# A change to a kernel

A Trainium2 kernel in raw Bass. Each change is traced through the code before it is run; then its result is given, and at the end why.

## The inputs

From the reference program:

~~~python
D_MODEL = 1024
BATCH = 1
SEQ = 512
DEPTH = 2
CHUNK = 64
N_MIXERS = 4
RMS_EPS = 1e-6
A_HEADS = 16
A_HEAD_DIM = D_MODEL // A_HEADS
A_WIDTH = A_HEADS * A_HEAD_DIM
A_LEFT_CHUNKS = 8
A_BAND = (A_LEFT_CHUNKS + 1) * CHUNK
A_MAX_REL = 256
A_REL_SIZE = (CHUNK - 1) + A_MAX_REL + 1
SG_FF = 6 * D_MODEL
SG_HALF = SG_FF // 2
SG_GROUPS = 8
SG_WINDOW = 128
GLA_HEADS = 4
GLA_KEY_WIDTH = D_MODEL // 2
GLA_VALUE_WIDTH = D_MODEL
GLA_DK = GLA_KEY_WIDTH // GLA_HEADS
GLA_DV = GLA_VALUE_WIDTH // GLA_HEADS
GLA_GATE_RANK = 16
GLA_TAU = 16.0
GLA_IN_WIDTH = 2 * GLA_KEY_WIDTH + 2 * GLA_VALUE_WIDTH + GLA_GATE_RANK
SB_HEADS = 16
SB_HEAD_DIM = D_MODEL // SB_HEADS
SB_WIDTH = SB_HEADS * SB_HEAD_DIM
SB_BLOCK = 128
FFN_HIDDEN = 4 * D_MODEL
DEPTH_2 = 1
ATTN_WIDTH = 512
N_HEADS = 8
HEAD_DIM = 64
N_KV_GROUPS = 2
HEADS_PER_GROUP = N_HEADS // N_KV_GROUPS
KV_WIDTH = N_KV_GROUPS * HEAD_DIM
CMP_LEN = 32
CMP_STRIDE = 16
CMP_HIDDEN = 256
SEL_BLOCK = 64
SEL_TOPN = 16
def setup_inputs(seed=0):
    out = dict(first_inputs(seed))
    for name, value in second_inputs(seed + 1).items():
        if name != "x":
            out[name + "_2"] = value
    return out
def setup_inputs(seed=0):
    import zlib
    import numpy as np
    out = dict(_drawn_inputs(seed))
    spreads = {}
    factors = {'norm_mix': 3.529,
     'a_q_gain': 8.0,
     'a_k_gain': 8.0,
     'a_rel_bias': 3.118,
     'b_v_gain': 6.637,
     'b_b_s': 5.618,
     'b_ada_2': 8.0,
     'norm_g_2': 8.0,
     'q_norm_g_2': 8.0,
     'k_cmp_norm_g_2': 21.679,
     'k_slc_norm_g_2': 8.0,
     'k_win_norm_g_2': 8.0,
     'cmp_pos_k_2': 8.0,
     'cmp_pos_v_2': 8.0,
     'cmp_w1_k_2': 6.278,
     'cmp_w2_k_2': 6.613,
     'ssm_a_re_2': 64.0,
     'ssm_a_im_2': 64.0,
     'ssm_log_dt_2': 64.0,
     'ssm_b_re_2': 64.0,
     'ssm_b_im_2': 64.0,
     'ssm_c_re_2': 64.0,
     'ssm_c_im_2': 64.0,
     'glu_w_2': 3.521,
     'glu_b_2': 200.0}
    for name, (base, spread) in spreads.items():
        noise = np.random.default_rng([zlib.crc32(name.encode()), seed]).standard_normal(out[name].shape)
        drawn = base * np.exp(spread * noise) if base else spread * noise
        out[name] = __import__('jax').numpy.asarray(drawn.astype(out[name].dtype))
    for name, factor in factors.items():
        out[name] = (out[name] * factor).astype(out[name].dtype)
    return out
~~~

## The kernel

This version passes the check below. Parts that the changes do not touch are left out, as marked.

~~~python
import concourse.bass as bass
from concourse import mybir
from concourse.alu_op_type import AluOpType as ALU
from contextlib import ExitStack
import math
F32 = mybir.dt.float32
F32R = mybir.dt.float32r
ACT = mybir.ActivationFunctionType
AX = mybir.AxisListType
P = 128
T = 512
D = 1024
KT = D // P
TT = T // P
HT = T // 2
# ... lines 16 to 31 left out
S_HQ = S_FFN1 + N_FFN
S_HKV = S_HQ + 2
# ... lines 34 to 41 stand in the diff
ADA2_TILES = 24
N_ADA = 2 * ADA_TILES + ADA2_TILES
# ... lines 44 to 47 left out
A_HEADS, HD = 16, 64
SG_HALF, SG_GROUPS = 3072, 8
H_HEADS, H_GROUPS, N_BR = 8, 2, 3
CMP_N, CMP_PAD = 31, 32
G_ALL, CH, ST, L = 32, 16, 64, 8
NCH = T // L
GB = 8
# ... lines 55 to 60 left out
def program(nc, I, out, tab_d, tz_d):
    ctx = ExitStack()
    with ctx:
        sems = {}
        def sem(name):
            if name not in sems:
                sems[name] = ctx.enter_context(nc.semaphore(name))
            return sems[name]
        def sb(name, shape, dt=F32):
            return ctx.enter_context(nc.sbuf_tensor(name, shape, dt))
        ARENA = nc.sbuf_base + 31 & ~31
        placed = [0]
        def at(name, offset, shape, dt=F32):
            size = 4 * math.prod(shape[1:])
            assert ARENA + offset + size <= nc.sbuf_usable_end, (name, offset, size)
            return nc.alloc_sbuf_tensor_at(name, shape, dt, offset=ARENA + offset)
        def seq(name, shape, dt=F32):
            o = placed[0]
            placed[0] += 4 * math.prod(shape[1:]) + 31 & ~31
            return at(name, o, shape, dt)
        K = 1024
        placed[0] = 109 * K
# ... lines 83 to 94 left out
        ident = seq("ident", [P, P])
# ... lines 96 to 101 left out
        neg_max = seq("neg_max", [P, 8])
        row_sum = seq("row_sum", [P, 8])
        row_inv = seq("row_inv", [P, 8])
# ... lines 105 to 133 left out
        b_vm = at("b_vm", 90 * K, [P, T])
        za = at("za", 0, [P, 4, T])
# ... lines 136 to 147 stand in the diff
        h_qr = at("h_qr", 56 * K, [P, TT, 512])
        h_kn = at("h_kn", 64 * K, [P, TT, 256])
# ... lines 150 to 152 left out
        crT = at("crT", 72 * K, [P, 2, T])
        bl_hi = at("bl_hi", 76 * K, [P, 16, 2 * CMP_PAD], F32R)
# ... lines 155 to 167 stand in the diff
        kg_b = seq("kg_b", [P, 4, HD])
        wg = seq("wg", [P, KT, 24])
# ... lines 170 to 175 stand in the diff
        kcsq = seq("kcsq", [CMP_PAD, H_GROUPS, HD])
# ... lines 177 to 184 stand in the diff
        s5_tab = seq("s5_tab", [P, TAB_W])
        PAR = ["xr", "th", "kk", "r1", "sn", "cs", "h2", "nr", "d2", "fr", "fs", "t1", "t2", "t3", "er", "ei"]
        par = {x: seq("s5_" + x, [P, GB]) for x in PAR}
# ... lines 188 to 207 left out
        def tables(tile):
            cut = parts(tile, TAB)
            return {name: v if name == "r8" else v.rearrange("p (g n) -> p g n", g=GB) for name, v in cut.items()}
        s5_i = parts(s5_in, dict(ar=GB, ai=GB, dt=GB, Bo=GB * CH, Bx=GB * CH, Co=GB * CH, Cx=GB * CH, sgn=2))
        s5_i = {n: v.rearrange("p (g c) -> p g c", c=CH) if n[0] in "BC" else v for n, v in s5_i.items()}
# ... lines 213 to 219 stand in the diff
        v_b = at("v_b", 44 * K, [P, GB, NCH])
        v_c = at("v_c", 90 * K, [P, GB, NCH])
# ... lines 222 to 230 left out
        ps = [ctx.enter_context(nc.psum_tensor(f"ps{b}", [P, 512], F32)) for b in range(8)]
        block = ctx.enter_context(nc.Block())
        class Count:
# ... lines 234 to 238 left out
            def add(self, name, n=1):
                self.at[name] = self.at.get(name, 0) + n
                return self(name)
            def base(self, name):
# ... lines 243 to 252 left out
        def ps_of(c):
            return ps[c.base("bank") % 8]
        def wait(eng, name, value):
            if not isinstance(value, int) or value > 0:
# ... lines 257 to 263 stand in the diff
                self.starts, self.uses = starts, uses
            def use(self, s):
                return self.starts.index(s) if s in self.starts else None
            def copy(self, s):
# ... lines 268 to 276 stand in the diff
            for i in range(4):
                sp.dma_start(ada_first[:, q * i:q * (i + 1), :], I["ada"][q * i:q * (i + 1)].rearrange("k p d -> p k d"))\
# ... lines 279 to 294 left out
        def _(gp):
# ... lines 296 to 305 left out
            gp.wait_ge(sem("acc_free"), 4 + 4 * len(A_WALK))
# ... lines 307 to 333 left out
            gp.wait_ge(sem("slab_used"), S_FFN0)
            s5_tables(0)
            gp.wait_ge(sem("slab_used"), S_BV)
            gp.wait_ge(sem("s5_stored"), 16 * (L + 1) * 2)
            gp.dma_start(b_ws[:], I["b_ws"]).then_inc(sem("bws_in"), 16)
            gp.dma_start(b_bs[:], I["b_bs"][0:1].to_broadcast([P, SG_GROUPS, P])).then_inc(sem("bws_in"), 16)
            ada(64, 2 * ADA_TILES)
            gp.wait_ge(sem("slab_used"), S_FFN1)
            s5_tables(1)
            gp.wait_ge(sem("ada_used"), N_ADA)
            gp.wait_ge(sem("s5_stored"), 16 * (L + 1) * NBLK)
            small = [("h_cmask", h_cmask), ("h_flag", h_flag), ("cos", cos), ("sin", sin), ("qg_b", qg_b), ("kg_b", kg_b),
                     ("wg", wg), ("posT", posT), ("w2c", w2c), ("kcg_b", kcg_b), ("h_mask", h_mask), ("glu_b", glu_b)]
            for name, tile in small:
# ... lines 348 to 356 stand in the diff
                gp.dma_start(Tz[b % 2][:], tz_d[b]).then_inc(sem(f"tab_in{b % 2}"), 16)
        @block.tensor
        def _(pe):
            c = Count()
            mm = nc.tensor.matmul
            def bank(full=False):
                wait(pe, "acc_free", c("bank", -7))
                b = ps_of(c)
                c.add("bank")
                return b
# ... lines 367 to 371 left out
            def slab_t(x, nk=KT, tiles=2, ready=None, first=True, final=True, after=None, banks=None, n=T):
                s = c.base("slab") % 2
                wait(pe, "lo_done", c("slab", 1))
                for m in range(tiles):
                    b = banks[m] if banks else bank()
                    for k in range(nk):
                        if ready and m == 0:
                            pe.wait_ge(sem(ready[0]), c(ready[1], k + 1))
                        cols = slice((k * tiles + m) * P, (k * tiles + m + 1) * P)
                        last = three(b[:, 0:n], (w_hi[s][:, cols], w_lo[s][:, cols]), (x[0](k), x[1](k)),
                                     first and k == 0, final and k == nk - 1)
                    last.then_inc(sem("slab_used" if m == tiles - 1 else "acc_full"), 1)
                    if after:
                        after(m)
                if ready:
                    c.add(ready[1], nk)
                c.add("slab")
            def tile_of(hi, lo):
                return (lambda k: hi[:, k, :]), (lambda k: lo[:, k, :])
            H = tile_of(h_hi, h_lo)
            def panel_natural():
                bs = [bank() for _ in range(TT)]
                for half in range(2):
                    s = c.base("slab") % 2
                    wait(pe, "lo_done", c("slab", 1))
                    for t in range(TT):
                        ts = slice(t * P, (t + 1) * P)
# ... lines 399 to 410 left out
            def sums(half):
# ... lines 412 to 415 left out
                for t in range(2):
                    ts = slice(HT * half + t * P, HT * half + (t + 1) * P)
# ... lines 418 to 420 left out
            def spread(half):
                n, _, b = norm_banks[half]
                pe.wait_ge(sem("acc_free"), n)
# ... lines 424 to 434 left out
            def half_tiles(x, half, ready, beside):
                for j in range(2):
                    s = (c.base("slab") + j) % 2
                    wait(pe, "lo_done", c("slab", 1 + j))
                    for m in range(2):
                        b = bank()
                        for k in range(KT):
                            ready(k)
                            cols, ts = slice((k * 2 + m) * P, (k * 2 + m + 1) * P), slice(HT * half, HT * half + HT)
# ... lines 444 to 497 left out
            def transposes(src, signal, parts=P):
                b, col = bank(), 0
                for a in src:
                    w = a.shape[0]
                    last = nc.tensor.transpose(b[0:a.shape[-1], col:col + w], a, ident[0:w, 0:w])
                    col += w
                last.then_inc(sem(signal), 1)
# ... lines 505 to 536 left out
            def side(plan, s, pair):
                u = plan.use(s)
                if u is None:
                    return
                sl = c.base("slab") % 2
                if plan.slab(s):
                    wait(pe, "lo_done", c("slab", 1))
                wait(pe, "side_free", base[0])
                base[0] += 1
                for k in range(KT):
                    o, w, x, move = pair(u, k, sl)
                    last = three(o, w, x, k == 0, k == KT - 1, weights_move=move)
                last.then_inc(sem("slab_used" if u % plan.uses == plan.uses - 1 else "acc_full"), 1)
                if u % plan.uses == plan.uses - 1:
                    c.add("slab")
# ... lines 552 to 602 left out
            pe.wait_ge(sem("acc_free"), c("bank"))
            def score_a(u):
                h, it = u
# ... lines 606 to 609 left out
                    pe.wait_ge(sem("side_free"), 2 * TT)
# ... lines 611 to 652 left out
            transposes([gT[:, t * P:(t + 1) * P] for t in range(TT)], "gates_turned")
            slab_t(H)
# ... lines 655 to 665 stand in the diff
                for half in range(2):
                    s = c.base("slab") % 2
                    wait(pe, "lo_done", c("slab", 1))
# ... lines 669 to 674 left out
                def turn(m, kind=kind):
                    if m == 0:
                        pe.wait_ge(sem("hT_copied"), kind + 1)
# ... lines 678 to 712 stand in the diff
                    src = [uT[:, b, :].rearrange("p (n j) -> p j n", j=L)[:, 4 * part + j, :] for j in range(4)]
                else:
                    src = [U[:, g, :] for g in range(8)]
                col = 0
                for a in src:
                    w = a.shape[0]
# ... lines 719 to 726 stand in the diff
            def states(blk):
                t = tables(s5_t[blk % 2])
# ... lines 729 to 759 left out
        def _(act):
            c = Count()
            A = nc.scalar.activation
            def split():
                n = c.base("split")
                if c.reg is None and n >= N_SLABS:
                    return
                s = n % 2
                act.wait_ge(sem(f"raw_in{s}"), (c("split", -s) if c.reg is None else c("split", -s)) * 8 + 16)
                wait(act, "slab_used", c("split", -1))
                A(w_hi[s][:], w_raw[:, s, :], ACT.Copy).then_inc(sem("hi_done"), 1)
                c.add("split")
            def full(m, tiles=2):
# ... lines 773 to 779 left out
            def skip_t(tiles=2):
                split()
                c.add("full", tiles - 1)
                c.add("bank", tiles)
                c.add("slab")
# ... lines 785 to 803 left out
            def square(o, half):
                act.wait_ge(sem("acc_free"), c("bank"))
                i = o if half is None else o + 3 * half
                ts = slice(0, T) if half is None else slice(HT * half, HT * half + HT)
# ... lines 808 to 845 left out
            SHIFT = 0, 24, 48, 72, 96
# ... lines 847 to 853 left out
                        act.wait_ge(sem("acc_free"), c("bank"))
# ... lines 855 to 861 left out
            def side(plan, s, place):
                if plan.slab(s):
                    split()
                u = plan.copy(s)
                if u is not None:
                    if u % plan.uses == plan.uses - 1:
                        c.add("slab")
                        act.wait_ge(sem("slab_used"), c("slab"))
                    else:
                        act.wait_ge(sem("acc_full"), c.add("full"))
                    o = place(u)
                    A(o, ps[7][:, 0:o.shape[-1]], ACT.Copy).then_inc(sem("side_free"), 1)
            def u_copy(b, part):
                act.wait_ge(sem("u_full"), 3 * b + part + 1)
                if part < 2:
                    o = U[:, :, 64 * part:64 * part + 64].rearrange("n g (j c) -> n j g c", c=CH)
                    A(o, ps[7][0:NCH, :].rearrange("n (j g c) -> n j g c", j=4, g=8), ACT.Copy).then_inc(sem("side_free"), 1)
                else:
                    A(UT[:, GB * b:GB * b + GB, :], ps[7][:].rearrange("p (g n) -> p g n", n=NCH), ACT.Copy).then_inc(sem("side_free"), 1)
# ... lines 881 to 964 left out
            def high_half(g, behind):
                ts = slice(HT * (g // 4), HT * (g // 4) + HT)
                act.wait_ge(sem("acc_free"), c("bank", -behind))
                A(hid_hi[:, g % 4, ts], relu2[:, g % 2, 0:HT], ACT.Copy).then_inc(sem("hid_hi_done"), 1)
            def high(g, behind):
                act.wait_ge(sem("acc_free"), c("bank", -behind))
# ... lines 971 to 992 left out
                        act.wait_ge(sem("acc_free"), c("bank"))
# ... lines 994 to 1023 left out
                        act.wait_ge(sem("acc_free"), c("bank"))
# ... lines 1025 to 1037 left out
            A(rstd[:], stat[:], ACT.Sqrt, bias=eps[:], scale=1.0 / HD).then_inc(sem("h_std"), 1)
# ... lines 1039 to 1045 left out
            A(rstd[:, 0:16], stat[:, 0:16], ACT.Sqrt, bias=eps[:], scale=1.0 / HD).then_inc(sem("h_std"), 1)
            c.add("bank")
            skip_t()
            c.add("bank")
# ... lines 1050 to 1056 stand in the diff
                    c.add("slab")
                c.add("bank", 2)
                skip_t()
                act.wait_ge(sem("hdn_copied"), kind + 1)
# ... lines 1061 to 1077 stand in the diff
                    act.wait_ge(sem("y_mm"), 2 * blk + q + 1)
                    o = y_nat[blk // 2][:, blk % 2, :, 64 * q:64 * q + 64].rearrange("n i (g c) -> n g i c", c=CH)
                    A(o, ps_of(c)[0:NCH, :].rearrange("n (g i c) -> n g i c", g=4, i=L), ACT.Gelu_apprx_tanh).then_inc(sem("yn_gelu"), 1)
                    c.add("bank")
            for ct in range(4):
                act.wait_ge(sem("yt_done"), ct + 1)
                A(y_hi[:, ct, :], yT[:, ct, :], ACT.Copy).then_inc(sem("y_hi_done"), 1)
                c.add("bank")
            split()
            for m in range(4):
                b = full(m, 4)
                if m >= 2:
                    act.wait_ge(sem("acc_free"), c("bank", -2))
                A(sg_t[:, m % 2, :], b[:], ACT.Sigmoid, bias=glu_b[:, m:m + 1]).then_inc(sem("sg_done"), 1)
# ... lines 1092 to 1097 left out
        def _(dve):
            c = Count()
            V = nc.vector
            tt, ts_, stt, cp = V.tensor_tensor, V.tensor_scalar, V.scalar_tensor_tensor, V.tensor_copy
            def step(ins, *more):
                for i in (ins, *more):
                    i.then_inc(sem("dve_step"), 1)
                    c.add("step")
                dve.wait_ge(sem("dve_step"), c("step"))
            def split():
                n = c.base("split")
                if c.reg is None and n >= N_SLABS:
                    return
                s = n % 2
                dve.wait_ge(sem("hi_done"), c("split", 1))
                tt(w_lo[s][:], w_raw[:, s, :], w_hi[s][:].bitcast(F32), ALU.subtract).then_inc(sem("lo_done"), 1)
                c.add("split")
            def full(m, tiles=2):
# ... lines 1116 to 1122 left out
            def free(ins, n=1):
                ins.then_inc(sem("acc_free"), n)
            def freed():
                dve.wait_ge(sem("acc_free"), c("bank"))
            def ada(n, which):
                for _ in range(n):
# ... lines 1129 to 1135 left out
                    V.tensor_tensor_reduce(out=w, in0=w, in1=cond[:, which, :], scale=1.0, scalar=0.0, op0=ALU.mult, op1=ALU.add,
                                           accum_out=mod_s[:, o:o + 1]).then_inc(sem("ada_used"), 1)
# ... lines 1138 to 1155 left out
            def add_square(o, half=None):
                n, i = c.base("tails") - 1, o + 3 * (half or 0)
                ts = slice(0, T) if half is None else slice(HT * half, HT * half + HT)
# ... lines 1159 to 1192 left out
            SHIFT = 0, 24, 48, 72, 96
# ... lines 1194 to 1598 left out
            def half(tile, k, between=lambda: None):
                split()
                for m in range(2):
                    b = full(m)
                    free(cp(tile[:, 2 * k + m, :], b[:]))
                    if m == 0:
                        between()
                c.add("slab")
            def blocks(kind):
                ins = []
# ... lines 1609 to 1618 left out
            def split_blocks(kind):
                step(cp(bl_hi[:], bl[:]))
                tt(bl_lo[:], bl[:], bl_hi[:].bitcast(F32), ALU.subtract).then_inc(sem("bl_done"), 1)
                dve.wait_ge(sem("bl_done"), kind + 1)
            half(crT, 0)
            dve.wait_ge(sem("gates_turned"), 1)
            free(cp(h_gts[:], ps_of(c)[:, 0:TT * 24].rearrange("p (t n) -> p t n", n=24)))
# ... lines 1626 to 1642 stand in the diff
                c.add("slab")
                if kind == 0:
# ... lines 1645 to 1651 left out
                V.engine_nop().then_inc(sem("hT_copied"), 1)
                if kind == 0:
                    split_blocks(1)
                def turned():
                    dve.wait_ge(sem("hT_turned"), kind + 1)
                    free(cp(hdn[:, kind, :, :], ps_of(c)[:, 0:4 * CMP_PAD].rearrange("p (m n) -> p m n", m=2)))
# ... lines 1658 to 1705 stand in the diff
                    if i >= 2:
                        dve.wait_ge(sem("hx_done"), i - 1)
                    tt(h_gate[:, i % 2, :], ps_of(c)[:], za[:, i, :], ALU.mult).then_inc(sem("hxo_gated"), 1)
                    c.add("bank")
                if i:
                    dve.wait_ge(sem("hxo_hi"), i)
                    free(V.engine_nop())
                    tt(o_lo[:, i - 1, :], h_gate[:, (i - 1) % 2, :], o_hi[:, i - 1, :].bitcast(F32), ALU.subtract).then_inc(sem("hx_done"), 1)
# ... lines 1714 to 1719 left out
            for blk in range(NBLK):
# ... lines 1721 to 1738 left out
                tt(v_b[:, :, 1:], wst[:, :, 0:NCH - 1], t["Ei"][:, :, 0:NCH - 1], ALU.mult).then_inc(sem("st_done"), 1)
            y_free(NBLK - 1)
            for ct in range(4):
                dve.wait_ge(sem("yt_full"), ct + 1)
                cp(yT[:, ct, :].rearrange("p (n i) -> p i n", i=L), ps_of(c)[:].rearrange("p (i n) -> p i n", n=NCH)).then_inc(sem("yt_done"), 1)
                dve.wait_ge(sem("yt_done"), ct + 1)
                free(V.engine_nop())
                c.add("bank")
# ... lines 1747 to 1752 stand in the diff
                if m >= 2:
                    dve.wait_ge(sem("mix_lo"), m - 1)
                free(tt(mx_t[:, m % 2, :], sg_t[:, m % 2, :], yT[:, m, :], ALU.mult))
                freed()
                tt(mx_t[:, m % 2, :], mx_t[:, m % 2, :], zs[:, m, :], ALU.mult).then_inc(sem("mx_done"), 1)
                dve.wait_ge(sem("mix_hi"), m + 1)
                tt(h_lo[:, 4 + m, :], mx_t[:, m % 2, :], h_hi[:, 4 + m, :].bitcast(F32), ALU.subtract).then_inc(sem("mix_lo"), 1)
            c.add("slab")
            for s in range(4):
                split()
                for m in range(2):
                    o = 2 * s + m
                    b = full(m)
                    stt(xT[:, o, :], b[:], mod[:, 112 + o:113 + o], xT[:, o, :], ALU.mult, ALU.add).then_inc(sem("x_final"), 1)
# ... lines 1767 to 1769 left out
def kernel(**inputs):
# ... lines 1771 to 1776 left out
        K, N = w.shape
        return w.reshape(K // 512, 4, 128, N // 512, 512).transpose(3, 0, 2, 1, 4).reshape(-1, 128, SLAB)
    def transposed(w):
        K, N = w.shape
        return w.reshape(8, 128, N // 256, 256).transpose(2, 1, 0, 3).reshape(-1, 128, SLAB)
    def down(w, parts):
        return [transposed(x) for x in np.split(w, parts, axis=0)]
# ... lines 1784 to 1792 left out
    q, kcr, vcr, ksl, vsl, kwn, vwn, z_a, g_br, u, z_s = (w[:, cols[i]:cols[i + 1]] for i in range(11))
    heads = lambda m, n: m.reshape(m.shape[0], 8, n)[:, order].reshape(m.shape[0], 8 * n)
    w_out = a["w_out_2"][0]
# ... lines 1796 to 1807 stand in the diff
    A = {"slabs": slabs, "ada": np.concatenate([ada(a["ada_w"][0]), ada(a["ada_w"][1]), ada(a["w_ada_2"][0])]),
         "xT": a["x"][0].T.reshape(KT, 128, T).transpose(1, 0, 2), "ident": np.eye(128),
# ... lines 1810 to 1812 left out
         "aqk_g": np.stack([np.tile(a["a_q_gain"][0], 2), np.tile(a["a_k_gain"][0], 2)], 1),
         "bv_g": col(a["b_v_gain"][0]), "c": np.concatenate([a["c"], a["c_2"]])}
    p, y = np.arange(128)[:, None], np.arange(T)[None, :]
    bias = a["a_rel_bias"][0][:, np.clip(p - y + 384, -63, 256) + 63]
# ... lines 1817 to 1822 left out
    A["h_cmask"] = tiles(np.where(np.arange(CMP_PAD)[None, :] * 16 + 31 <= t[:, None], 0.0, -BIG))
    A["h_cmask"][:, :, CMP_N] = -BIG
    A["h_flag"] = tiles((t >= 31)[:, None])[:, :, 0]
# ... lines 1826 to 1838 left out
    half = np.repeat([-1.0, 1.0], 64)
# ... lines 1840 to 1851 left out
    arrays, I = {}, {}
# ... lines 1853 to 1855 left out
        I[name] = nc.dram_tensor(f"in_{name}", v.shape, F32, kind="ExternalInput").ap()
# ... lines 1857 to 1863 left out
~~~

## The check

Each version is built for the chip and then run in the instruction-level simulator with its race detector on. The run must end, and the outputs must be finite and agree with the reference within bounds. A version can fail by a data race, a semaphore race, a deadlock, NaN or inf, wrong values, a read of memory that it has not written, or a refusal by the build. The simulator fills memory that was never written with NaN and refuses most reads of bytes that still belong to an earlier tile.

## Change 1, to the kernel above

~~~diff
--- before.py
+++ after.py
@@ -34,8 +34,8 @@
 S_HCR = S_HKV + 2
 S_HCK = S_HCR + 2
 S_HCV = S_HCK + 3
-S_HU = S_HCV + 4
-S_HGLU = S_HU + 2
+S_HZ = S_HCV + 3
+S_HGLU = S_HZ + 3
 S_HOUT = S_HGLU + 1
 N_SLABS = S_HOUT + 4
 ADA_TILES = 48
@@ -136,12 +136,12 @@
         zs = at("zs", 8 * K, [P, 4, T])
         uT = at("uT", 16 * K, [P, 4, T])
         hq = at("hq", 24 * K, [P, 4, T])
-        hqr = at("hqr", 32 * K, [P, 4, T])
-        hk = at("hk", 40 * K, [P, 2, T])
+        hqr_hi = at("hqr_hi", 32 * K, [P, 4, T], F32R)
+        hqr_lo = at("hqr_lo", 64 * K, [P, 4, T], F32R)
+        hk_hi = at("hk_hi", 40 * K, [P, 2, T], F32R)
         hv = at("hv", 44 * K, [P, TT, 256])
-        h_p = at("h_p", 48 * K, [P, 4, T])
-        h_pt = at("h_pt", 56 * K, [P, 3, T])
-        h_s = at("h_s", 62 * K, [P, 3, T])
+        h_p = at("h_p", 48 * K, [P, 5, T])
+        h_pt = at("h_pt", 58 * K, [P, 3, T])
         h_o = at("h_o", 72 * K, [P, TT, 512])
         h_qn = at("h_qn", 48 * K, [P, TT, 512])
         h_sq = at("h_sq", 56 * K, [P, TT, 512])
@@ -155,13 +155,18 @@
         bl_lo = at("bl_lo", 80 * K, [P, 16, 2 * CMP_PAD], F32R)
         bl = at("bl", 84 * K, [P, 16, 2 * CMP_PAD])
         h_mask = at("h_mask", 88 * K, [P, T])
+        c_s = at("c_s", 90 * K, [P, TT * H_GROUPS * CMP_PAD])
+        c_pt = at("c_pt", 91 * K, [P, 2, P])
+        vblk = at("vblk", 92 * K, [P, 4, HD])
         placed[0] = 93 * K
         h_cmask = seq("h_cmask", [P, TT, CMP_PAD])
         h_gts = seq("h_gts", [P, TT, N_BR * H_HEADS])
         h_flag = seq("h_flag", [P, TT])
-        kcT = seq("kcT", [P, CMP_PAD])
-        vc = seq("vc", [CMP_PAD, H_GROUPS, HD])
-        wbr = seq("wbr", [P, 4])
+        kblk = seq("kblk", [P, H_GROUPS * CMP_PAD])
+        c_m = seq("c_m", [P, TT, H_GROUPS])
+        c_w = seq("c_w", [P, TT, H_GROUPS])
+        h_w = seq("h_w", [P, 2, 2, H_GROUPS])
+        hk_lo = at("hk_lo", placed[0], [P, 2, T], F32R)
         cos = seq("cos", [P, TT, 32])
         sin = seq("sin", [P, TT, 32])
         qg_b = seq("qg_b", [P, HD])
@@ -170,6 +175,7 @@
         wg_hi = seq("wg_hi", [P, KT, 24], F32R)
         wg_lo = seq("wg_lo", [P, KT, 24], F32R)
         posT = seq("posT", [P, 2, 32])
+        c_t = at("c_t", placed[0], [P, TT * H_GROUPS, HD])
         w2c = seq("w2c", [P, 2, 2, HD])
         hdn = seq("hdn", [P, 2, 2, 2 * CMP_PAD])
         kcn = seq("kcn", [CMP_PAD, H_GROUPS, HD])
@@ -177,8 +183,10 @@
         kcg_b = seq("kcg_b", [CMP_PAD, HD])
         kst = seq("kst", [CMP_PAD, 4])
         glu_b = seq("glu_b", [P, 4])
+        U = at("U", placed[0], [NCH, GB, L * CH])
         gT = seq("gT", [N_BR * H_HEADS, T])
         hT = seq("hT", [2 * CMP_PAD, 2, 256])
+        h_q4 = seq("h_q4", [P, 4, HD])
         assert placed[0] <= 109 * K, placed
         placed[0] = 44 * K
         s5_in = seq("s5_in", [P, S5_IN])
@@ -213,7 +221,6 @@
         tab = tables(s5_tab)
         s5_t = at("s5_t0", 125 * K, [P, TAB_W]), at("s5_t1", 16 * K, [P, TAB_W])
         Tz = at("Tz0", 125 * K + 4 * TAB_W, [P, GB, L * CH]), at("Tz1", 16 * K + 4 * TAB_W, [P, GB, L * CH])
-        U = at("U", 68 * K, [NCH, GB, L * CH])
         UT = at("UT", 80 * K, [P, G_ALL, NCH])
         y_nat = at("y_nat0", 0, [NCH, 2, L, P]), at("y_nat1", 72 * K, [NCH, 2, L, P])
         v_a = at("v_a", 42 * K, [P, GB, NCH])
@@ -257,7 +264,7 @@
                 eng.wait_ge(sem(name), value)
         A_WALK = [("p", 0), ("p", 1), ("x", 0), ("p", 2), ("x", 1), ("p", 3), ("x", 2), ("v", 0), ("x", 3)]
         UNITS_A = [(h, it) for h in range(A_HEADS) for it in range(TT)]
-        UNITS_H = [(i, g, it, br) for i in range(4) for g in range(H_GROUPS) for it in range(TT) for br in range(N_BR)]
+        UNITS_H = [(i, it, br, g) for i in range(4) for it in range(TT) for br in (1, 2) for g in range(H_GROUPS)]
         NUA, NUH = len(UNITS_A), len(UNITS_H)
         class Side:
             def __init__(self, starts, uses):
@@ -268,9 +275,16 @@
                 return self.use(s - 1)
             def slab(self, s):
                 return s in self.starts[::self.uses]
-        SIDE_A, SIDE_H = Side([4 * u for u in range(2 * TT)], TT), Side([22 * u for u in range(4)], 2)
-        U_STEPS = {start + d: (b, part) for b, start in enumerate(SIDE_H.starts) for part, d in enumerate((4, 8, 12))}
-        U_USES = len(U_STEPS)
+        SIDE_A, SIDE_H = Side([4 * u for u in range(2 * TT)], TT), Side([1, 11, 22, 33, 44, 55], 2)
+        KCT_STEP = 4
+        U_STEPS = {step: (n // 3, n % 3) for n, step in enumerate((15, 16, 17, 19, 20, 21, 24, 25, 26, 28, 29, 30))}
+        CMP_STEPS = {step: (n // 3, n % 3) for n, step in enumerate((6, 9, 13, 23, 27, 31, 35, 38, 41, 46, 50, 57))}
+        CMP_ADD = {16 * i + 22: i for i in range(4)}
+        ZA_STEP = SIDE_H.starts[1] + 2
+        H_USES = sorted([*SIDE_H.starts, KCT_STEP, *U_STEPS, *CMP_STEPS])
+        H_READ = len(SIDE_A.starts) + 1 + H_USES.index(SIDE_H.starts[-1]) + 1
+        ZA_READ = len(SIDE_A.starts) + 1 + H_USES.index(SIDE_H.starts[1]) + 1
+        SIDE_ALL = len(SIDE_A.starts) + 1 + len(H_USES)
         @block.sync
         def _(sp):
             q = ADA_FIRST // 4
@@ -348,9 +362,9 @@
                 gp.dma_start(tile[:], I[name]).then_inc(sem("h_in"), 16)
             for b in range(NBLK):
                 if b == 0:
-                    gp.wait_ge(sem("side_free"), len(SIDE_A.starts) + len(SIDE_H.starts) + U_USES)
+                    gp.wait_ge(sem("side_free"), H_READ)
                 elif b == 1:
-                    gp.wait_ge(sem("ho_done"), NUH)
+                    gp.wait_ge(sem("h_added"), 4)
                 else:
                     gp.wait_ge(sem("y_mm"), 2 * (b - 1))
                 gp.dma_start(s5_t[b % 2][:], tab_d[b]).then_inc(sem(f"tab_in{b % 2}"), 16)
@@ -655,11 +669,11 @@
             pe.wait_ge(sem("hq_done"), 1)
             for i in range(4):
                 transposes([h_qn[:, t, i * P:(i + 1) * P] for t in range(TT)], "hx_full")
-            for i in range(4):
-                transposes([h_qr[:, t, i * P:(i + 1) * P] for t in range(TT)], "hx_full")
             pe.wait_ge(sem("hk_done"), 1)
             for i in range(2):
                 transposes([h_kr[:, t, i * P:(i + 1) * P] for t in range(TT)], "hx_full")
+            for i in range(4):
+                transposes([h_qr[:, t, i * P:(i + 1) * P] for t in range(TT)], "hx_full")
             for kind in range(2):
                 pe.wait_ge(sem("bl_done"), kind + 1)
                 b = bank()
@@ -678,35 +692,20 @@
                         transposes([hT[:, kind, j * P:(j + 1) * P] for j in range(2)], "hT_turned")
                 slab_t(H, after=turn)
             pe.wait_ge(sem("hdn_done"), 2)
-            b = bank()
+            pe.wait_ge(sem("acc_free"), c("bank"))
+            wait(pe, "side_free", base[0])
+            base[0] += 1
             for kind in range(2):
                 for g in range(H_GROUPS):
                     for m in range(2):
                         col = (kind * 2 + g) * HD
-                        last = mm(b[0:CMP_PAD, col:col + HD], hdn[:, kind, m, g * CMP_PAD:(g + 1) * CMP_PAD], w2c[:, kind, m, :],
+                        last = mm(ps[7][0:CMP_PAD, col:col + HD], hdn[:, kind, m, g * CMP_PAD:(g + 1) * CMP_PAD], w2c[:, kind, m, :],
                                   start=m == 0, stop=m == 1)
             last.then_inc(sem("kc_full"), 1)
-            slab_t(H)
-            pe.wait_ge(sem("kcn_done"), 1)
-            transposes([kcn[:].rearrange("n g d -> n (g d)")], "kct_full")
-            pe.wait_ge(sem("acc_free"), c("bank"))
-            def score_h(u):
-                i, g, it, br = u
-                r, ts = slice(HD * g, HD * g + HD), slice(it * P, (it + 1) * P)
-                if br == 0:
-                    return hq[r, i, ts], kcT[r, :], CMP_PAD
-                return hqr[r, i, ts], hk[r, br - 1, 0:P * (it + 1)], P * (it + 1)
-            def value_h(u, j):
-                i, g, it, br = u
-                return vc[:, g, :] if br == 0 else hv[:, j, (br - 1) * P + g * HD:(br - 1) * P + (g + 1) * HD]
             def pair_h(u, k, sl):
                 cols = slice((2 * k + u % 2) * P, (2 * k + u % 2 + 1) * P)
                 return ps[7][:], (w_hi[sl][:, cols], w_lo[sl][:, cols]), (h_hi[:, k, :], h_lo[:, k, :]), False
-            def beside_h(s):
-                side(SIDE_H, s, pair_h)
-                if s not in U_STEPS:
-                    return
-                b, part = U_STEPS[s]
+            def turn_u(b, part):
                 pe.wait_ge(sem("side_free"), base[0])
                 base[0] += 1
                 if part < 2:
@@ -719,8 +718,65 @@
                     last = nc.tensor.transpose(ps[7][0:a.shape[-1], col:col + w], a, ident[0:w, 0:w])
                     col += w
                 last.then_inc(sem("u_full"), 1)
-            attention(UNITS_H, score_h, value_h, "h", beside_h)
-            pe.wait_ge(sem("ho_done"), NUH)
+            def compressed(i, part):
+                pe.wait_ge(sem("side_free"), base[0])
+                base[0] += 1
+                if part == 0:
+                    for it in range(TT):
+                        last = mm(ps[7][:, 64 * it:64 * it + 64], hq[:, i, it * P:(it + 1) * P], kblk[:], start=True, stop=True)
+                    last.then_inc(sem("c_full"), 1)
+                elif part == 1:
+                    pe.wait_ge(sem("c_exp"), i + 1)
+                    for h in range(2):
+                        last = nc.tensor.transpose(ps[7][:, h * P:(h + 1) * P], c_s[:, h * P:(h + 1) * P], ident[:])
+                    last.then_inc(sem("c_turned"), 1)
+                else:
+                    for h in range(2):
+                        last = mm(ps[7][:, 256 * h:256 * h + 256], c_pt[:, h, :], vblk[:], start=True, stop=True)
+                    last.then_inc(sem("c_out"), 1)
+            for s in range(NUH + 4):
+                if s < NUH and s % 2 == 0:
+                    i, it, br, _ = UNITS_H[s]
+                    n, ts = P * (it + 1), slice(it * P, (it + 1) * P)
+                    if s >= 2:
+                        pe.wait_ge(sem("hs_done"), s - 1)
+                    for a, b in ((0, 0), (0, 1), (1, 0)):
+                        for g in range(H_GROUPS):
+                            r = slice(HD * g, HD * g + HD)
+                            last = mm(ps[(s + g) % 3][:, 0:n], (hqr_hi, hqr_lo)[a][r, i, ts], (hk_hi, hk_lo)[b][r, br - 1, 0:n],
+                                      start=(a, b) == (0, 0), stop=(a, b) == (1, 0))
+                    last.then_inc(sem("hs_full"), 1)
+                u = s - 3
+                if 0 <= u < NUH:
+                    n = P * (UNITS_H[u][1] + 1)
+                    pe.wait_ge(sem("hp_ready"), u + 1)
+                    if u >= 2:
+                        pe.wait_ge(sem("hpt_ready"), u - 1)
+                    for j in range(0, n, P):
+                        last = nc.tensor.transpose(ps[3 + u % 2][:, j:j + P], h_p[:, u % 5, j:j + P], ident[:])
+                    last.then_inc(sem("ht_full"), 1)
+                u = s - 4
+                if 0 <= u < NUH:
+                    i, it, br, g = UNITS_H[u]
+                    pe.wait_ge(sem("hpt_ready"), u + 1)
+                    if u % 4 == 0 and u >= 8:
+                        pe.wait_ge(sem("ho_done"), u // 4 - 1)
+                    o, vc = ps[5 + u // 4 % 2][:, (u % 4) * HD:(u % 4 + 1) * HD], slice((br - 1) * P + g * HD, (br - 1) * P + (g + 1) * HD)
+                    for j in range(it + 1):
+                        last = mm(o, h_pt[:, u % 3, j * P:(j + 1) * P], hv[:, j, vc], start=j == 0, stop=j == it)
+                    last.then_inc(sem("ho_full"), 1)
+                side(SIDE_H, s, pair_h)
+                if s == KCT_STEP:
+                    pe.wait_ge(sem("kcn_done"), 1)
+                    pe.wait_ge(sem("side_free"), base[0])
+                    base[0] += 1
+                    nc.tensor.transpose(ps[7][:, 0:CMP_PAD], kcn[:].rearrange("n g d -> n (g d)"), ident[0:CMP_PAD, 0:CMP_PAD])\
+                      .then_inc(sem("kct_full"), 1)
+                if s in U_STEPS:
+                    turn_u(*U_STEPS[s])
+                if s in CMP_STEPS:
+                    compressed(*CMP_STEPS[s])
+            pe.wait_ge(sem("h_added"), 4)
             for i in range(4):
                 transposes([h_o[:, t, i * P:(i + 1) * P] for t in range(TT)], "hxo_full")
             pe.wait_ge(sem("side_free"), base[0])
@@ -1050,7 +1106,14 @@
             skip_t()
             act.wait_ge(sem("gates_copied"), 1)
             A(h_gts[:], h_gts[:], ACT.Sigmoid).then_inc(sem("gts_done"), 1)
-            c.add("bank", 10)
+            c.add("bank", 4)
+            for i in range(6):
+                act.wait_ge(sem("hx_full"), 5 + i)
+                if i < 2:
+                    A(hk_hi[:, i, :], ps_of(c)[:], ACT.Copy).then_inc(sem("hx_hi"), 1)
+                else:
+                    A(hqr_hi[:, i - 2, :], ps_of(c)[:], ACT.Copy, scale=HD ** -0.5).then_inc(sem("hx_hi"), 1)
+                c.add("bank")
             for kind in range(2):
                 for _ in range(2):
                     split()
@@ -1061,17 +1124,44 @@
                 A(hdn[:, kind, :, :], hdn[:, kind, :, :], ACT.Gelu_apprx_tanh).then_inc(sem("hdn_done"), 1)
             act.wait_ge(sem("kc_red"), 1)
             A(kst[:, 0:2], kst[:, 0:2], ACT.Sqrt, bias=eps[0:CMP_PAD, :], scale=1.0 / HD).then_inc(sem("kc_std"), 1)
-            skip_t()
-            c.add("bank", 2)
-            act.wait_ge(sem("z_copied"), 1)
-            A(za[:], za[:], ACT.Silu).then_inc(sem("z_done"), 1)
-            A(zs[:], zs[:], ACT.Silu).then_inc(sem("z_done"), 1)
-            attention(UNITS_H, lambda u: CMP_PAD if u[3] == 0 else P * (u[2] + 1), "h", SIDE_H,
-                      lambda u: uT[:, u, :])
+            def place_z(u):
+                return za[:, 2 + u, :] if u < 2 else zs[:, u - 2, :]
+            for s in range(NUH + 3):
+                side(SIDE_H, s, place_z)
+                if s - 1 in U_STEPS:
+                    u_copy(*U_STEPS[s - 1])
+                if s - 1 in CMP_STEPS and CMP_STEPS[s - 1][1] == 1:
+                    i = CMP_STEPS[s - 1][0]
+                    act.wait_ge(sem("c_turned"), i + 1)
+                    if i:
+                        act.wait_ge(sem("c_out"), i)
+                    A(c_pt[:].rearrange("p a b -> p (a b)"), ps[7][:, 0:256], ACT.Copy).then_inc(sem("side_free"), 1)
+                if s - 2 in CMP_STEPS and CMP_STEPS[s - 2][1] == 0:
+                    act.wait_ge(sem("c_sub"), CMP_STEPS[s - 2][0] + 1)
+                    A(c_s[:], c_s[:], ACT.Exp).then_inc(sem("c_exp"), 1)
+                if s == ZA_STEP:
+                    act.wait_ge(sem("side_free"), ZA_READ)
+                    A(za[:], za[:], ACT.Silu).then_inc(sem("za_done"), 1)
+                u = s - 3
+                if 0 <= u < NUH:
+                    n = P * (UNITS_H[u][1] + 1)
+                    act.wait_ge(sem("ht_full"), u + 1)
+                    if u >= 3:
+                        act.wait_ge(sem("ho_full"), u - 2)
+                    A(h_pt[:, u % 3, 0:n], ps[3 + u % 2][:, 0:n], ACT.Copy).then_inc(sem("hpt_ready"), 1)
+                if s < NUH:
+                    n = P * (UNITS_H[s][1] + 1)
+                    act.wait_ge(sem("hs_done"), s + 1)
+                    if s % 4 == 0 and s >= 8:
+                        act.wait_ge(sem("hw_done"), s // 4 - 1)
+                    A(h_p[:, s % 5, 0:n], h_p[:, s % 5, 0:n], ACT.Exp, bias=neg_max[:, s % 8:s % 8 + 1], scale=-1.0,
+                      accum_out=row_sum[:, s % 8:s % 8 + 1]).then_inc(sem("hp_ready"), 1)
             for i in range(4):
                 act.wait_ge(sem("hxo_gated"), i + 1)
                 A(o_hi[:, i, :], h_gate[:, i % 2, :], ACT.Copy).then_inc(sem("hxo_hi"), 1)
                 c.add("bank")
+            act.wait_ge(sem("side_free"), SIDE_ALL)
+            A(zs[:], zs[:], ACT.Silu).then_inc(sem("zs_done"), 1)
             for blk in range(NBLK):
                 c.add("bank", 2)
                 for q in range(2):
@@ -1626,17 +1716,21 @@
             c.add("bank")
             freed()
             V.engine_nop().then_inc(sem("gates_copied"), 1)
-            step(V.memset(bl[:], 0.0))
+            step(V.memset(bl[:], 0.0), V.memset(kblk[:], 0.0), V.memset(vblk[:], 0.0))
             blocks(0)
             split_blocks(0)
-            half(za, 0)
-            for i in range(8):
+            half(uT, 0)
+            for i in range(4):
                 dve.wait_ge(sem("hx_full"), i + 1)
-                free(ts_((hq if i < 4 else hqr)[:, i % 4, :], ps_of(c)[:], HD ** -0.5, None, ALU.mult))
+                free(ts_(hq[:, i, :], ps_of(c)[:], HD ** -0.5, None, ALU.mult))
                 c.add("bank")
             for i in range(2):
-                dve.wait_ge(sem("hx_full"), 9 + i)
-                free(cp(hk[:, i, :], ps_of(c)[:]))
+                dve.wait_ge(sem("hx_hi"), i + 1)
+                free(tt(hk_lo[:, i, :], ps_of(c)[:], hk_hi[:, i, :].bitcast(F32), ALU.subtract))
+                c.add("bank")
+            for i in range(4):
+                dve.wait_ge(sem("hx_hi"), 3 + i)
+                free(stt(hqr_lo[:, i, :], ps_of(c)[:], HD ** -0.5, hqr_hi[:, i, :].bitcast(F32), ALU.mult, ALU.subtract))
                 c.add("bank")
             for kind in range(2):
                 split()
@@ -1658,48 +1752,88 @@
                     c.add("bank")
                     freed()
                     V.engine_nop().then_inc(sem("hdn_copied"), 1)
-                half(za if kind == 0 else zs, 1 - kind, turned)
+                half(uT if kind == 0 else za, 1 - kind, turned)
             dve.wait_ge(sem("kc_full"), 1)
-            b = ps_of(c)
-            c.add("bank")
-            step(cp(kcn[:], b[0:CMP_PAD, 0:2 * HD].rearrange("n (g d) -> n g d", d=HD)),
-                 cp(vc[:], b[0:CMP_PAD, 2 * HD:4 * HD].rearrange("n (g d) -> n g d", d=HD)))
-            free(tt(kcsq[:], kcn[:], kcn[:], ALU.mult))
-            freed()
+            kc = ps[7][0:CMP_PAD, :].rearrange("n (k g d) -> n k g d", k=4, d=HD)
+            step(cp(kcn[:], kc[:, 0, :, :]), *[cp(vblk[CMP_PAD * r:CMP_PAD * (r + 1), r, :], kc[:, 1, r % 2, :]) for r in range(4)])
+            V.engine_nop().then_inc(sem("side_free"), 1)
+            step(tt(kcsq[:], kcn[:], kcn[:], ALU.mult))
             V.tensor_reduce(kst[:, 0:2], kcsq[:], AX.X, ALU.add).then_inc(sem("kc_red"), 1)
-            dve.wait_ge(sem("kc_std"), 1)
-            step(V.reciprocal(kst[:, 2:4], kst[:, 0:2]))
-            step(tt(kcn[:], kcn[:], kst[:, 2:4].unsqueeze(2).to_broadcast([CMP_PAD, 2, HD]), ALU.mult))
-            tt(kcn[:], kcn[:], kcg_b[:].unsqueeze(1).to_broadcast([CMP_PAD, 2, HD]), ALU.mult).then_inc(sem("kcn_done"), 1)
-            half(zs, 1)
-            freed()
-            V.engine_nop().then_inc(sem("z_copied"), 1)
-            dve.wait_ge(sem("kct_full"), 1)
-            free(cp(kcT[:], ps_of(c)[:, 0:CMP_PAD]))
-            c.add("bank")
             dve.wait_ge(sem("gts_done"), 1)
-            def mask_h(u):
-                i, g, it, br = u
-                return h_cmask[:, it, :] if br == 0 else h_mask[:, P * (TT - 1 - it):T]
-            def combine_h(u, unit):
-                i, g, it, br = unit
-                hp = 2 * i + g
-                w = wbr[:, u % 4:u % 4 + 1]
-                step(stt(w, row_inv[:, u % 8:u % 8 + 1], h_flag[:, it:it + 1] if br == 0 else 1.0,
-                         h_gts[:, it, N_BR * hp + br:N_BR * hp + br + 1], ALU.mult, ALU.mult))
-                dve.wait_ge(sem("ho_full"), u + 1)
-                o, p_ = h_o[:, it, hp * HD:(hp + 1) * HD], ps[5 + u % 2][:, 0:HD]
-                if br == 0:
-                    ins = ts_(o, p_, w, None, ALU.mult)
-                else:
-                    dve.wait_ge(sem("ho_done"), u)
-                    ins = stt(o, p_, w, o, ALU.mult, ALU.add)
-                ins.then_inc(sem("ho_done"), 1)
-            attention(UNITS_H, lambda u: CMP_PAD if u[3] == 0 else P * (u[2] + 1), mask_h, combine_h, "h", SIDE_H)
-            c.add("slab", 2)
-            c.add("full", 2)
-            dve.wait_ge(sem("z_done"), 2)
-            dve.wait_ge(sem("ho_done"), NUH)
+            for s in range(NUH + 7):
+                if s < NUH:
+                    it = UNITS_H[s][1]
+                    n = P * (it + 1)
+                    dve.wait_ge(sem("hs_full"), s // 2 + 1)
+                    if s >= 5:
+                        dve.wait_ge(sem("ht_full"), s - 4)
+                    V.tensor_tensor_reduce(out=h_p[:, s % 5, 0:n], in0=ps[s % 3][:, 0:n], in1=h_mask[:, P * (TT - 1 - it):T], scale=-1.0,
+                                           scalar=3e38, op0=ALU.add, op1=ALU.min, accum_out=neg_max[:, s % 8:s % 8 + 1])\
+                     .then_inc(sem("hs_done"), 1)
+                if SIDE_H.slab(s):
+                    split()
+                if s == 2:
+                    dve.wait_ge(sem("kc_std"), 1)
+                    step(V.reciprocal(kst[:, 2:4], kst[:, 0:2]))
+                    step(tt(kcn[:], kcn[:], kst[:, 2:4].unsqueeze(2).to_broadcast([CMP_PAD, 2, HD]), ALU.mult))
+                    tt(kcn[:], kcn[:], kcg_b[:].unsqueeze(1).to_broadcast([CMP_PAD, 2, HD]), ALU.mult).then_inc(sem("kcn_done"), 1)
+                if s == KCT_STEP + 1:
+                    dve.wait_ge(sem("kct_full"), 1)
+                    step(*[cp(kblk[HD * g:HD * g + HD, CMP_PAD * g:CMP_PAD * (g + 1)], ps[7][HD * g:HD * g + HD, 0:CMP_PAD])
+                           for g in range(H_GROUPS)])
+                    V.engine_nop().then_inc(sem("side_free"), 1)
+                if s - 1 in CMP_STEPS:
+                    i, part = CMP_STEPS[s - 1]
+                    cs = c_s[:].rearrange("p (j n) -> p j n", n=CMP_PAD)
+                    cm, cw = c_m[:].rearrange("p t g -> p (t g)"), c_w[:].rearrange("p t g -> p (t g)")
+                    if part == 0:
+                        dve.wait_ge(sem("c_full"), i + 1)
+                        if i:
+                            dve.wait_ge(sem("c_turned"), i)
+                        step(tt(c_s[:].rearrange("p (t g n) -> p t g n", t=TT, n=CMP_PAD),
+                                ps[7][:, 0:256].rearrange("p (t g n) -> p t g n", t=TT, n=CMP_PAD),
+                                h_cmask[:].unsqueeze(2).to_broadcast([P, TT, H_GROUPS, CMP_PAD]), ALU.add))
+                        V.engine_nop().then_inc(sem("side_free"), 1)
+                        step(V.tensor_reduce(cm, cs, AX.X, ALU.max))
+                        tt(cs, cs, cm.unsqueeze(2).to_broadcast([P, TT * H_GROUPS, CMP_PAD]), ALU.subtract).then_inc(sem("c_sub"), 1)
+                    elif part == 1:
+                        dve.wait_ge(sem("c_exp"), i + 1)
+                        step(V.tensor_reduce(cm, cs, AX.X, ALU.add))
+                        step(V.reciprocal(cw, cm))
+                        step(tt(c_w[:], c_w[:], h_flag[:].unsqueeze(2).to_broadcast([P, TT, H_GROUPS]), ALU.mult))
+                        step(tt(c_w[:], c_w[:], h_gts[:, :, 6 * i:6 * i + 6].rearrange("p t (g b) -> p t g b", b=N_BR)[:, :, :, 0], ALU.mult))
+                    else:
+                        dve.wait_ge(sem("c_out"), i + 1)
+                        if i:
+                            dve.wait_ge(sem("h_added"), i)
+                        step(tt(c_t[:], ps[7][:].rearrange("p (j d) -> p j d", d=HD),
+                                cw.unsqueeze(2).to_broadcast([P, TT * H_GROUPS, HD]), ALU.mult))
+                        V.engine_nop().then_inc(sem("side_free"), 1)
+                q = (s - 6) // 4
+                if s >= 6 and s % 4 == 2 and q < NUH // 4:
+                    i, it = UNITS_H[4 * q][0:2]
+                    dve.wait_ge(sem("hp_ready"), 4 * q + 4)
+                    h4 = slice(4 * (q % 2), 4 * (q % 2) + 4)
+                    step(V.reciprocal(row_inv[:, h4], row_sum[:, h4]))
+                    tt(h_w[:, q % 2, :, :], row_inv[:, h4].rearrange("p (b g) -> p b g", g=H_GROUPS),
+                       h_gts[:, it, 6 * i:6 * i + 6].rearrange("p (g b) -> p b g", b=N_BR)[:, 1:N_BR, :], ALU.mult).then_inc(sem("hw_done"), 1)
+                q = (s - 8) // 4
+                if s >= 8 and s % 4 == 0 and q < NUH // 4:
+                    i, it = UNITS_H[4 * q][0:2]
+                    dve.wait_ge(sem("hw_done"), q + 1)
+                    dve.wait_ge(sem("ho_full"), 4 * q + 4)
+                    step(tt(h_q4[:], ps[5 + q % 2][:, 0:256].rearrange("p (j d) -> p j d", d=HD),
+                            h_w[:, q % 2, :, :].rearrange("p b g -> p (b g)").unsqueeze(2).to_broadcast([P, 4, HD]), ALU.mult))
+                    tt(h_o[:, it, i * P:(i + 1) * P].rearrange("p (g d) -> p g d", d=HD), h_q4[:, 0:2, :], h_q4[:, 2:4, :], ALU.add)\
+                      .then_inc(sem("ho_done"), 1)
+                    dve.wait_ge(sem("ho_done"), q + 1)
+                if s in CMP_ADD:
+                    i = CMP_ADD[s]
+                    tt(h_o[:, :, i * P:(i + 1) * P], h_o[:, :, i * P:(i + 1) * P],
+                       c_t[:].rearrange("p (t g) d -> p t (g d)", g=H_GROUPS), ALU.add).then_inc(sem("h_added"), 1)
+            c.add("slab", 3)
+            c.add("full", 3)
+            dve.wait_ge(sem("za_done"), 1)
             for i in range(5):
                 if i < 4:
                     dve.wait_ge(sem("hxo_full"), i + 1)
@@ -1747,6 +1881,7 @@
                 dve.wait_ge(sem("y_hi_done"), ct + 1)
                 tt(y_lo[:, ct, :], yT[:, ct, :], y_hi[:, ct, :].bitcast(F32), ALU.subtract).then_inc(sem("y_lo_done"), 1)
             split()
+            dve.wait_ge(sem("zs_done"), 1)
             for m in range(4):
                 full(m, 4)
                 dve.wait_ge(sem("sg_done"), m + 1)
@@ -1796,12 +1931,12 @@
     w_out = np.concatenate([w_out[:512].reshape(8, 64, D)[order].reshape(512, D), w_out[512:]])
     glu = a["glu_w_2"][0].reshape(4, 128, 512).transpose(1, 0, 2).reshape(1, 128, SLAB)
     a_in = a["a_w_in"][0]
-    za = transposed(heads(z_a, 64))
+    za, us = transposed(heads(z_a, 64)), transposed(u)
     slabs = np.concatenate([natural(a_in[:, :2560]), transposed(a_in[:, 2560:]), transposed(a["a_w_out"][0])] + ffn(0)
                            + [natural(b_in[:, SG_HALF:])] + b_slabs + ffn(1)
                            + [natural(heads(q, 64)), natural(np.concatenate([ksl, kwn, vsl, vwn], 1)),
-                              transposed(np.concatenate([kcr, vcr], 1)), za[:1]] + down(a["cmp_w1_k_2"][0], 2) + [za[1:]]
-                           + down(a["cmp_w1_v_2"][0], 2) + [transposed(z_s), transposed(u), glu, transposed(w_out)])
+                              transposed(np.concatenate([kcr, vcr], 1)), us[:1]] + down(a["cmp_w1_k_2"][0], 2) + [us[1:]]
+                           + down(a["cmp_w1_v_2"][0], 2) + [za, transposed(z_s), glu, transposed(w_out)])
     assert slabs.shape == (N_SLABS, 128, SLAB), slabs.shape
     col = lambda v: v.reshape(-1, 128).T
     ada = lambda m: m.T.reshape(-1, 128, D)
~~~

### Trace

1. Hunks in order.
   - Constants: `S_HU` becomes `S_HZ = S_HCV + 3`.
   - Tiles: `hqr`/`hk` become F32R hi/lo pairs; `h_p` has 5 slots and `h_pt` moves to 58K. New are `c_s`, `c_pt`, `vblk`, `kblk`, `c_m`, `c_w`, `h_w`, `h_q4`. `hk_lo`, `c_t` and `U` are overlays.
   - Schedule: `UNITS_H` has 64 units; side starts, `U_STEPS`, `CMP_STEPS`, and the counts `H_READ`, `ZA_READ`, `SIDE_ALL` are new.
   - GpSimd: table waits use `H_READ` and `h_added`.
   - PE: key transposes precede the `h_qr` ones, `kc` goes to ps[7], and a hand-written loop covers 68 steps.
   - ACT: `hx_hi` copies, a loop of 67 steps, late `zs` Silu.
   - DVE: lo parts, `kblk`/`vblk`, a loop of 71 steps, a `zs_done` wait.
   - Host: slab order changes.

2. Space from 93K, in bytes. h_cmask 512, h_gts 384, h_flag 32, kblk 256, c_m, c_w and h_w 96: 1280. cos, sin 1024, qg_b 256, kg_b 1024, wg, wg_hi, wg_lo 2304: 5888. posT 256: 6144. w2c and hdn 2048: 8192. kcn, kcsq 1024, kcg_b 256, kst and glu_b 64: 9536. gT and hT 4096, h_q4 1024: 14656, under 16384.

3. Do the overlays hit live bytes? `hk_lo` takes 4096 bytes: cos through wg_hi (3840) and 256 of wg_lo. It is written after `hx_hi` 1, hence after `hx_full` 5, which PE issues behind the gate matmuls and `hk_done`. `c_t` covers exactly w2c and hdn, last read before `kc_full`. `U` covers exactly gT and hT; h_q4 starts behind it. U is first written at ACT step 16, after the hT transposes.

4. `hqr_lo` at 64K to 72K overlaps h_kn, and the key tiles at lines 150-152 are left out. Its first write waits `hx_hi` 3, so `hx_full` 7; both key transposes ended at 6. That explains the swap. h_p slot 4 and h_pt overlap h_qr, read by `hx_full` 10, before the loop.

5. Bank counts. PE loses kc 1, slab 2, kct 1. ACT loses `skip_t()` 2 and `c.add("bank", 2)`; its old 10 is now 4+6. DVE loses 1+2+1. All agree at minus 4.

6. Slabs. us[0], two w1_k, us[1], two w1_v, za[0], then za[1], zs[0], zs[1]: three after `S_HCV + 3`. DVE copies `half(uT,0)`, `half(uT,1)`, `half(za,0)`; `place_z` gives za[2], za[3], zs[0..3]. Splits on ACT and DVE fall at steps 1, 22, 44, as PE's `lo_done` waits do. DVE adds slab 3, full 3; ACT adds the same inside `side`. N_SLABS is unchanged.

7. Can `side_free` be met by a wrong increment? After attention A it is 8, after kc 9. The 31 later steps are disjoint: 1, 4, 6, 9, 11, 13, 15... Each PE use waits for the previous free, so increments from ACT and DVE are serial. Step 11 has index 4, so ZA_READ = 14, which is za[3]'s copy. Step 55 has index 29, so H_READ = 39; SIDE_ALL = 40.

8. Scores, s=0: banks 0 and 1; s=2: banks 2 and 0, waiting `hs_done` 1; s=62: banks 2 and 0, waiting 61, so units 59 and 60 are read. The g=0 and g=1 row tiles never share a bank. One increment on the last matmul covers both, because the Trainium skill (TensorE) says matmuls complete in program order.

9. Slots. h_p at s=5 waits `ht_full` 1. neg_max slot 0 is rewritten at s=8 after `ht_full` 4, which implies the exp of unit 0 ended. row_sum slot 0 at ACT s=8 waits `hw_done` 1, from DVE step 6. h_pt unit 3 waits `ho_full` 1. ps[3] for unit 2 waits `hpt_ready` 1. ps[5] for unit 8 waits `ho_done` 1, from DVE step 8, needing `ho_full` 4 from PE step 7.

10. Does a middle trip lock? PE 23 waits the step-22 copy, made at ACT 23. Part 0 is freed by DVE 24, which needs `hs_full` 13, raised by PE 24 before its side work. PE 24's `turn_u` then runs, ACT 25 copies it and takes `c_sub` from DVE 24. PE 27 finds `c_exp` 2. PE 16 needs `hpt_ready` 13 from ACT 15, which needs `ht_full` 13 from PE 15. No cycle.

11. Compressed branch. kblk puts group g at rows 64g, columns 32g, so `hq` gives columns (t, g, n). Each 128-column half transposes to rows r = 2(t%2)+g; vblk row block r holds value group r%2; output lands at j = 2t+g, matching `c_w`. kblk and vblk are memset and stepped before filling. c_s reuse waits `c_turned`, c_pt reuse `c_out`, c_t reuse `h_added`. Is c_pt ready for PE part 2 at step 13? ACT's copy is the `side_free` increment PE waited for at step 11. Fully masked rows are finite and `h_flag` zeroes them.

12. Combination. Quad order is (b, g); h_w takes h_gts columns 6i+3g+b, b = 1, 2; h_q4[0:2]+h_q4[2:4] sums branches. The sign holds: h_p = -(s+mask), accumulator min = -max, exp with scale -1 and that bias. h_o for i=0 is complete at DVE step 20, added at 22; for i=3, 68 and 70, inside range(71).

13. Legality. PSUM inputs are one per DVE instruction; patterns have at most three free dims; DVE starts at partitions 0, 32, 64, 96. The new two-SBUF-input instructions start both at 0. Same-engine reads after writes go through `step` or a semaphore, as the VectorE page of the Trainium skill demands. PSUM groups sharing ps[5], ps[6] or ps[7] are sequential, so clearing written bits harms no open sum.

14. Tail. The h_o transposes wait `h_added` 4; banks 3 and 4 were drained by `hpt_ready` 64, bank 7 by DVE step 58. Table 1 at 16K waits `h_added` 4, after uT, hq and hqr_hi are read. zs Silu waits 40 and the gate waits `zs_done`.

15. Nothing found fails. Unseen are the prior owners of 16K to 24K when uT is filled early, the key tile placement and any other use of `S_HU`. The riskiest new access is `hqr_lo` over the key tiles, closed by `dve.wait_ge(sem("hx_hi"), 3 + i)` behind the reordered transposes. The forecast is a pass.

Verdict before the run: it passes the check (chance of passing: 80 in 100).

### Result

The version passed the check.

## Why change 1 passed

A near version failed with a data race:

~~~text
PsumBankConflict: PSUM bank conflict (core 0): DVE READ(ps6) and the earlier PE WRITE(ps6) both use PSUM bank 6, partitions 0-31, and nothing orders them: the earlier instruction is PE instruction #7597 and engine DVE is only synchronized with PE instructions through #7593.
Prior Instruction I-9298 :  PE Matmult out=[dt.float32@ps6_set+256:[[512, 128], [1, 64]]] in=[dt.float32@hv_112_set+256:[[1024, 128], [1, 64]], dt.float32@h_pt_114_set+640:[[1536, 128], [1, 128]]] start_tensor_calc=False stop_tensor_calc=True tile_size=(128, 128) tile_position=(0, 0)  update:S[ho_full]++1
[cut]
~~~

From that version to this one (the hunks that bear on the fault; 4 others are left out):

~~~diff
--- before.py
+++ after.py
@@ -762,5 +762,5 @@
                     if u % 4 == 0 and u >= 8:
                         pe.wait_ge(sem("ho_done"), u // 4 - 1)
-                    o, vc = ps[6][:, (u % 8) * HD:(u % 8 + 1) * HD], slice((br - 1) * P + g * HD, (br - 1) * P + (g + 1) * HD)
+                    o, vc = ps[5 + u // 4 % 2][:, (u % 4) * HD:(u % 4 + 1) * HD], slice((br - 1) * P + g * HD, (br - 1) * P + (g + 1) * HD)
                     for j in range(it + 1):
                         last = mm(o, h_pt[:, u % 3, j * P:(j + 1) * P], hv[:, j, vc], start=j == 0, stop=j == it)
@@ -1823,5 +1823,5 @@
                     dve.wait_ge(sem("hw_done"), q + 1)
                     dve.wait_ge(sem("ho_full"), 4 * q + 4)
-                    step(tt(h_q4[:], ps[6][:, 256 * (q % 2):256 * (q % 2) + 256].rearrange("p (j d) -> p j d", d=HD),
+                    step(tt(h_q4[:], ps[5 + q % 2][:, 0:256].rearrange("p (j d) -> p j d", d=HD),
                             h_w[:, q % 2, :, :].rearrange("p b g -> p (b g)").unsqueeze(2).to_broadcast([P, 4, HD]), ALU.mult))
                     tt(h_o[:, it, i * P:(i + 1) * P].rearrange("p (g d) -> p g d", d=HD), h_q4[:, 0:2, :], h_q4[:, 2:4, :], ALU.add)\
~~~

Value outputs are the easy place to break. PE accumulates unit u+1 onward while DVE evacuates a finished quad, and `ho_full` orders only the quad's own four units.

In this version `ps[5 + u // 4 % 2]` and `ps[5 + q % 2]` alternate banks. Units 0 to 3 fill ps5 and units 4 to 7 fill ps6 while DVE reads ps5. Unit 8 returns to ps5 only after `ho_done` 1, which follows the stepped read.

The near version put both quads in `ps[6]`, in separate column halves. The named write has output offset 256, h_pt offset 640 (slot 1, j=1) and hv offset 256 (j=1, branch 1, g=0). That fits unit 4 (unit 52 fits too; the first is likely).

At step 8 DVE waits `hs_full` 5. The next PE instructions are two transposes for unit 5 and two value matmuls for unit 4, so #7593 is likely the last score matmul and #7597 the named one. DVE's likely read is quad 0, in the other columns.

The message calls this a bank conflict despite the separate columns. The PSUM page of the Trainium skill agrees: the hazard is per bank and 32-partition quadrant, not per address. The near version on a chip: not run.

Here scores use banks 0 to 2, kept safe by `pe.wait_ge(sem("hs_done"), s - 1)`, and transposes use 3 and 4, so banks 5 and 6 are free for value outputs.

The trace in hindsight. The forecast was right. Step 9 comes nearest to deciding it: it closes ps5 reuse at unit 8 through `ho_done` 1. It never asks what PE writes during DVE's read of quad 0, and step 15 ranks `hqr_lo` as the main risk instead.

Step 8 is false in "row tiles never share a bank". At s=0, g=0 uses ps0; at s=2, g=1 uses (2+1)%3 = 0, ps0 again. The wait for `hs_done` 1 separates them.

The pass settles, for the simulator, the doubts over lines left out: the key tile placement in step 4, and in step 15 the owners of 16K to 24K and other uses of `S_HU`. Step 4's overlap argument rested partly on those unseen tiles.

To carry over. When a change batches several PSUM outputs for one evacuation, check that the matmuls running during the read target another bank, not merely other columns, and that returning to the read bank waits for the read's completion.
